# A change to a kernel

A Trainium2 kernel in raw Bass. Each change is traced through the code before it is run; then its result is given, and at the end why.

## The inputs

From the reference program:

~~~python
D_MODEL = 1024
BATCH = 1
SEQ = 512
DEPTH = 2
HEAD_DIM = 64
BLOCK = 128
A_Q_HEADS = 8
A_KV_HEADS = 2
A_WINDOW = 128
B_Q_HEADS = 8
B_KV_HEADS = 2
CMP_LEN = 32
CMP_STRIDE = 16
CMP_HIDDEN = 128
SLC_LEN = 64
N_SLC = 16
N_LOCAL_SLC = 2
B_WINDOW = 512
D_FF = 2816
CONV_WIDTH = 3
ROPE_THETA = 10000.0
EPS = 1e-6
TINY = 1e-30
A_WIDTH = A_Q_HEADS * HEAD_DIM
A_KV_WIDTH = A_KV_HEADS * HEAD_DIM
B_WIDTH = B_Q_HEADS * HEAD_DIM
B_KV_WIDTH = B_KV_HEADS * HEAD_DIM
N_NSA_GATES = 3 * B_Q_HEADS
IN_SIZES = (A_WIDTH, A_KV_WIDTH, A_KV_WIDTH,
            B_WIDTH, B_KV_WIDTH, B_KV_WIDTH, B_KV_WIDTH, B_KV_WIDTH, B_KV_WIDTH, B_KV_WIDTH,
            N_NSA_GATES, D_MODEL, D_MODEL)
IN_COLS = sum(IN_SIZES)
N_A_LAYERS = DEPTH // 2
N_B_LAYERS = DEPTH - N_A_LAYERS
DN_HEADS = 8
DN_HEAD_DIM = D_MODEL // DN_HEADS
DN_WIDTH = DN_HEADS * DN_HEAD_DIM
CONV_K = 4
DN_CHUNK = 64
DA_HEADS = 8
DA_HEAD_DIM = D_MODEL // (2 * DA_HEADS)
DA_V_DIM = 2 * DA_HEAD_DIM
Q_BLOCK = 128
def setup_inputs(seed=0):
    out = dict(first_inputs(seed))
    for name, value in second_inputs(seed + 1).items():
        if name != "x":
            out[name + "_2"] = value
    return out
def setup_inputs(seed=0):
    import zlib
    import numpy as np
    out = dict(_drawn_inputs(seed))
    spreads = {}
    factors = {'cmp_b1': 3.075,
     'ffn_conv_b': 3.242,
     'a_norm_w_2': 6.255,
     'b_lambda_2': 7.12,
     'b_subln_w_2': 6.424}
    for name, (base, spread) in spreads.items():
        noise = np.random.default_rng([zlib.crc32(name.encode()), seed]).standard_normal(out[name].shape)
        drawn = base * np.exp(spread * noise) if base else spread * noise
        out[name] = __import__('jax').numpy.asarray(drawn.astype(out[name].dtype))
    for name, factor in factors.items():
        out[name] = (out[name] * factor).astype(out[name].dtype)
    return out
~~~

## The kernel

This version passes the check below. Parts that the changes do not touch are left out, as marked.

~~~python
from contextlib import ExitStack, contextmanager
import math
import numpy as np
import concourse.bass as bass
from concourse import mybir
F32 = mybir.dt.float32
I32 = mybir.dt.int32
U32 = mybir.dt.uint32
F32R = mybir.dt.float32r
ALU = mybir.AluOpType
ACT = mybir.ActivationFunctionType
AX = mybir.AxisListType.X
P = 128
T = 512
NT = T // P
D = 1024
KD = D // P
LAYERS = 2
HD = 64
R = 8
HIGHS = 2
# ... lines 22 to 29 left out
SCALE = HD ** -0.5
# ... lines 31 to 34 left out
PAD = FIRST_SLOTS - LAYERS * sum(S_LAYER)
# ... lines 36 to 69 left out
class Sequence:
    def __init__(self, eng, settled, old, new, *channels):
        self.eng, self.settled, self.old, self.new = eng, settled, old, new
# ... lines 73 to 79 left out
    def step(self, mark=None, ch=None, inc=1):
        ch = ch or self.chief
        self.n[ch] = self.n.get(ch, 0) + inc
        if mark:
            self.new.marks[self.tag + mark] = {ch: (self.n[ch], [name for name, _ in self.loops])}
        return inc
# ... lines 86 to 88 left out
    def value(self, ch, n, loops, back=None):
# ... lines 90 to 105 left out
    def at(self, mark, of=None, back=None, first=False):
        counts = self.old.marks.get(self.tag + mark) or self.old.marks.get(mark)
        if counts is None:
            return 1
        ch = of or next(iter(counts))
        n, loops = counts[ch]
        return self.value(ch, n, [] if first else loops, back)
    def so_far(self, ch=None):
        ch = ch or self.chief
        return self.value(ch, self.n[ch], [name for name, _ in self.loops])
    def following(self, ch, plus=1):
# ... lines 117 to 135 left out
        for ch, n in self.n.items():
# ... lines 137 to 139 left out
    def count_of(self, tile, low, high):
        self.eng.sem_inc(self.settled, 1)
        return self.eng.value_load(tile, min_val=low, max_val=high)
def build(nc, ins, out, old, new):
    ctx = ExitStack()
    with ctx:
        def sb(name, shape, dt=F32):
            return ctx.enter_context(nc.sbuf_tensor(name, shape, dt))
        def semaphore(name):
            return ctx.enter_context(nc.semaphore(name))
        pe_done, act_done, dve_done, pool_done = (semaphore(n) for n in ("pe_done", "act_done", "dve_done", "pool_done"))
        slot_used = semaphore("slot_used")
        weights_cast, weights_split = semaphore("weights_cast"), semaphore("weights_split")
        settled = semaphore("settled")
        const_in, positions_in, gains_in, small_in, result_out = (
            semaphore(n) for n in ("const_in", "positions_in", "gains_in", "small_in", "result_out"))
        x_in = [semaphore(f"x_in{k}") for k in range(KD)]
        rows_gathered, rows_scattered, rows_written = (
            [semaphore(f"{n}{i}") for i in range(2)] for n in ("rows_gathered", "rows_scattered", "rows_written"))
        rows_back = [semaphore(f"rows_back{t}") for t in range(NT)]
        slot_in = [semaphore(f"slot_in{r}") for r in range(R)]
        expert_in = [[semaphore(f"expert_in{m}_{p}") for p in range(SLOTS_JOB)] for m in range(2)]
        (expert_used, expert_cast, expert_split, rows_turned, rows_high, rows_low, gate_silu, hidden_made,
         hidden_turned, hidden_high, hidden_low, output_out, gather_number, scatter_number) = (
            [semaphore(f"{n}{m}") for m in range(2)]
# ... lines 165 to 167 left out
        psum = ctx.enter_context(nc.psum_tensor("psum", [P, 8, 512], F32))
        const = sb("const", [P, CC_COLS])
        def cc(name):
            return const[:, CC[name][0]:CC[name][1]]
        ident, ones, perm = cc("ident"), cc("ones"), cc("perm")
# ... lines 173 to 188 left out
        ring_r = nc.alloc_sbuf_tensor_at("ring_rounded", [P, R * D], F32R, offset=nc.sbuf_base - 4 * R * D) \
            .rearrange("p (a c) -> p a c", a=R)
        x = sb("x", [P, KD, T])
        ARENA = 37464
        arena = sb("arena", [P, ARENA])
        arena_start = nc.sbuf_base - 4 * ARENA
        def rounded(name, part):
            tiles, cols = part.shape[1:]
            twin = nc.alloc_sbuf_tensor_at(name, [P, tiles * cols], F32R, offset=arena_start + 4 * part.offset)
            return twin.rearrange("p (a c) -> p a c", a=tiles)
        used = [0]
        def take(*dims):
# ... lines 201 to 204 left out
            part = arena[:, start:start + n]
            if len(dims) > 1:
                letters = "abcd"[:len(dims)]
                part = part.rearrange(f"p ({' '.join(letters)}) -> p {' '.join(letters)}",
# ... lines 209 to 216 left out
        sq = sigb
# ... lines 218 to 226 left out
        cosT, sinT, rs = take(T), take(T), take(T)
# ... lines 228 to 246 left out
        highs = rounded("highs", arena[:, ARENA - HIGHS * D:].rearrange("p (a c) -> p a c", a=HIGHS))
# ... lines 248 to 257 left out
        def two_highs(name, part):
            both_ = rounded(name, part.rearrange("p (a b) t -> p a (b t)", b=2))
            return [both_[:, i, :] for i in range(2)]
# ... lines 261 to 284 left out
        xh = rounded("x_part0", take(KD, T))
        xl = [rounded(f"x_low{k}", (take(T) if k < 4 else z_slot(k)).unsqueeze(1))[:, 0] for k in range(KD)]
        late = arena[:, late_start:late_start + 8 * T].rearrange("p (a t) -> p a t", t=T)
        kd_b, vb_b, X_b = ([take(T), late[:, 2 * n], late[:, 2 * n + 1]] for n in range(3))
        K_b, T1_b, tg_b = ([take(T) for _ in range(n)] for n in (3, 2, 2))
        lt_b, M_b = ([take(T), late[:, 6 + n]] for n in range(2))
        K0_b, dm_b, osq_b = (take(T) for _ in range(3))
# ... lines 292 to 295 left out
        zo_high = [rounded(f"zo_high{g}", q_of(g).unsqueeze(1))[:, 0] for g in range(DH)]
        zo_low = [rounded(f"zo_low{g}", z_of(g).unsqueeze(1))[:, 0] for g in range(DH)]
# ... lines 298 to 306 left out
        assert used[0] <= ARENA - HIGHS * D
        used[0] = 0
        sq3 = take(KD, T)
        kda = take(KD, T)
        vda = take(NT, D)
        qda = take(KD, T)
        oda = take(KD, T)
        osq = take(KD, T)
        xlow3 = take(KD, T)
        pda = take(6, T)
        ptd = take(2, T)
        rs3 = take(T)
# ... lines 319 to 326 stand in the diff
        sq4 = ehigh[:, 0:4].rearrange("p a (b t) -> p (a b) t", t=T)
        htm = ehigh[:, 4:8]
        yt = ehigh[:, 8:12]
        y2 = ew[:, 0:8].rearrange("p (a b) c -> p a b c", b=2)
        rs4 = ew[:, 8, 0:T]
        lg = take(NT, 36)
        rt_all = take(6 * NT, 32)
        rt = [rt_all[:, NT * i:NT * i + NT] for i in range(6)]
        rc = take(24, NT)
# ... lines 336 to 351 left out
        ew_r, ehigh_r = ([rounded(f"{name}_r{p}", part[:, p:p + 1])[:, 0] for p in range(SLOTS_JOB)]
                         for name, part in (("ew", ew), ("ehigh", ehigh)))
        xT_high_r, xT_low_r, hT_high_r, hT_low_r = (rounded(n, v) for n, v in (
# ... lines 355 to 360 left out
        CHAIN = [(j, kind, qt, [k for k in (qt - 1, qt) if k >= 0] if kind == "A" else list(range(qt + 1)))
                 for j in range(4) for qt in range(NT) for kind in ("A", "cmp", "slc", "win")]
        NP = len(CHAIN)
        KEYS = {"A": 0, "slc": 1, "win": 2}
        def bank_of_tile(r):
            return r if r < 5 else (r - 5) % 4
        def bank_before(r):
            return r - 5 if r < 9 else r - 4
        LAST_PAIR_LAST = (0, 1, 2, 4, 5, 6, 3, 7)
# ... lines 370 to 382 stand in the diff
            _, kind, _, kts = CHAIN[p]
            return NC if kind == "cmp" else P * len(kts)
        @blk.sync
        def _(sp):
            seq = Sequence(sp, settled, old, new, "dma_const", "dma_pos", "dma_gains", "dma_x", "dma_out", "dma_small")
            apart = SM["gains"][1]
            sp.dma_start(small[:, 0:apart], ins["small"][0][:, 0:apart]).then_inc(gains_in, 16)
            for k in range(KD):
                sp.dma_start(x[:, k, :], ins["xT"][:, k, :]).then_inc(x_in[k], 16)
# ... lines 392 to 399 left out
            for r in range(4, R):
# ... lines 401 to 403 left out
            def used(turn, r):
                sp.wait_ge(slot_used, turn * R + (r + 1))
            def fill(i0, i1):
                with sp.Fori(i0, i1) as i:
                    for r in range(R):
                        used(i, r)
                        sp.dma_start(ring[:, r, :], wstream[bass.ds(i * R + r, 1)]
                                     .rearrange("o p n -> (o p) n")).then_inc(slot_in[r], 16)
            def fill_experts(m):
# ... lines 413 to 423 left out
                first = expert(0)
# ... lines 425 to 456 left out
        def _(pool):
            seq = Sequence(pool, settled, old, new, "pool", "dma_g0", "dma_g1", "dma_y0", "dma_y1")
            pool.sem_inc(pool_done, seq.step(inc=16))
# ... lines 460 to 512 left out
            def at(table):
                return bass.IndirectOffsetOnAxis(ap=table, axis=0)
            for m in ("m0", "m1"):
                pool.wait_ge(dve_done, seq.at(f"{m}.start"))
                pool.sem_inc(settled, 1)
# ... lines 518 to 524 left out
                pool.wait_ge(slot_used, seq.at(f"{m}.ex.begin.pe", of="slot"))
# ... lines 526 to 530 left out
                def number(dst, table, job, numbered):
                    pool.sem_inc(settled, 1)
                    pool.tensor_copy(dst.bitcast(I32), table[:, bass.ds(job, 1)].bitcast(I32)).then_inc(numbered, 1)
                    pool.wait_ge(numbered, job + 1)
                    pool.sem_inc(settled, 1)
# ... lines 536 to 541 left out
                def scatter(job):
                    number(sidx, idx, job, scatter_number[mi])
                    pool.wait_ge(output_out[mi], job + 2)
                    pool.sem_inc(settled, 1)
# ... lines 546 to 565 left out
        def _(pe):
            seq = Sequence(pe, settled, old, new, "pe", "slot", "split_pe")
            pe.sem_inc(pe_done, seq.step(inc=64))
            pe.sem_inc(slot_used, seq.step(ch="slot", inc=R))
# ... lines 570 to 575 left out
            def slot():
# ... lines 577 to 579 left out
            def weights():
                c = seq.n["slot"]
                pe.wait_ge(weights_split, seq.following("split_pe"))
                seq.step(ch="split_pe")
                return highs[:, c % HIGHS, :], ring_r[:, c % R, :]
            def product(acc, lhs, rhs, start, stop):
                pe.matmul(acc, lhs[0], rhs[0], start=start, stop=False)
                pe.matmul(acc, lhs[0], rhs[1], start=False, stop=False)
                return pe.matmul(acc, lhs[1], rhs[0], start=False, stop=stop)
            def tile(stage, r, src, drained=act_done, first=None):
                if r >= 4:
                    pe.wait_ge(drained, seq.at(f"{stage}.d{r - 4}"))
                w = [v.rearrange("p (k c) -> p k c", c=P) for v in weights()]
                for k in range(KD):
                    if r == 0 and first:
                        pe.wait_ge(dve_done, seq.at(f"{first}.lo{k}"))
                    mm = product(psum[:, r % 4, :], [v[:, k, :] for v in w],
                                 [v[:, k, :] for v in src], k == 0, k == KD - 1)
                mm.then_inc(slot_used, seq.step(f"{stage}.t{r}", ch="slot"))
# ... lines 599 to 638 left out
            def idle_products(n, bank):
                for _ in range(n):
                    pe.matmul(psum[:, bank, :], ones, const[:, 0:512], start=True, stop=True)
# ... lines 642 to 676 left out
            for l in range(LAYERS):
              with seq.layer(l):
# ... lines 679 to 744 left out
                def turn(p):
                    _, kind, qt, kts = CHAIN[p]
# ... lines 747 to 757 left out
                def weigh(p):
                    j, kind, qt, kts = CHAIN[p]
                    cols_out = slice(0, P) if kind == "A" else slice(P, 2 * P)
                    first, last = kind in ("A", "cmp"), kind in ("A", "win")
# ... lines 762 to 997 left out
            for r in range(8):
# ... lines 999 to 1005 left out
                for k in range(KD):
                    if r == 0:
                        pe.wait_ge(dve_done, seq.at(f"zo.lo{k}"))
                    mm = product(psum[:, WO_BANK[r % 4], :], [v[:, k, :] for v in w], [zo_high[k], zo_low[k]],
                                 k == 0, k == KD - 1)
                mm.then_inc(slot_used, seq.step(f"wo.t{r}", ch="slot"))
            layer_norm_sums("l0", sq2, total2, (7, 1))
            def experts(m, xsrc):
# ... lines 1014 to 1016 left out
                for k in range(KD):
# ... lines 1018 to 1022 left out
                    if k == 3:
                        pe.matmul(psum[:, 5, NT:NT + 36], ones, bias_rows[:, int(m[1]), :], start=True, stop=True)
                        pe.wait_ge(act_done, seq.at(f"{stage}.rs"))
# ... lines 1026 to 1147 left out
            pe.sem_inc(settled, 1)
# ... lines 1149 to 1152 left out
            def scores2(u):
                hd_, qt = u // 4, u % 4
                if qt == 0:
                    pe.wait_ge(act_done, seq.at(f"qk.d{2 * hd_ + 1}"))
                if u >= 2:
                    pe.wait_ge(act_done, seq.at(f"a{u - 2}.e"))
                for s_ in range(2):
                    dims = slice(HD * s_, HD * s_ + HD)
                    pe.matmul(psum[:, 2 * (u % 2) + s_, 0:(qt + 1) * P], qda[dims, hd_, qt * P:(qt + 1) * P],
                              kda[dims, hd_, 0:(qt + 1) * P], start=True, stop=True) \
                        .then_inc(pe_done, seq.step(f"a{u}.S"))
            for r in range(2 * FIRST_HEADS):
# ... lines 1165 to 1172 left out
                w = [v.rearrange("p (k c) -> p k c", c=P) for v in weights()]
                for k in range(KD):
                    mm = product(psum[:, bank_of[r], :], [v[:, k, :] for v in w], [v[:, k, :] for v in x_parts],
                                 k == 0, k == KD - 1)
                mm.then_inc(slot_used, seq.step(f"qk.t{r}", ch="slot"))
            fill_weights = []
            def fill_step(i):
                n, k = i // KD, i % KD
                if k == 0:
                    pe.wait_ge(act_done, seq.at(f"qk.d{2 * FIRST_HEADS + n - 2}"))
                    fill_weights[:] = [v.rearrange("p (k c) -> p k c", c=P) for v in weights()]
                mm = product(psum[:, (5, 7)[n % 2], :], [v[:, k, :] for v in fill_weights],
                             [v[:, k, :] for v in x_parts], k == 0, k == KD - 1)
                if k == KD - 1:
                    mm.then_inc(slot_used, seq.step(f"qk.t{2 * FIRST_HEADS + n}", ch="slot"))
            def turn2(u):
                pe.wait_ge(dve_done, seq.at(f"a{u}.p"))
                if u:
                    pe.wait_ge(act_done, seq.at(f"a{u - 1}.t"))
                for i in range(u % 4 + 1):
                    mm = pe.transpose(psum[:, 4, i * P:(i + 1) * P], pda[:, 2 * (u % 3), i * P:(i + 1) * P], ident)
                mm.then_inc(pe_done, seq.step(f"a{u}.T"))
            def weigh2(u):
# ... lines 1196 to 1211 stand in the diff
                    scores2(u + 2)
                steps = list(range(done, done + FILL[u]))
                done += FILL[u]
# ... lines 1215 to 1232 stand in the diff
        def _(act):
            seq = Sequence(act, settled, old, new, "act", "dma_h0", "dma_h1", "dma_b0", "dma_b1", "dma_b2", "dma_b3", "cast", "stream_act")
            seq.step(ch="stream_act", inc=R)
            act.sem_inc(act_done, seq.step(inc=64))
            for mi in range(2):
                act.sem_inc(output_out[mi], 1)
            def meet(stage):
                seq.note(f"{stage}.begin.act")
                act.wait_ge(act_done, seq.so_far())
                act.wait_ge(pe_done, seq.at(f"{stage}.begin.pe"))
                act.wait_ge(slot_used, seq.at(f"{stage}.begin.pe", of="slot"))
                act.wait_ge(dve_done, seq.at(f"{stage}.begin.dve"))
            def cast_weights(passed_over=0):
                r, value = seq.arrival("stream_act")
                act.wait_ge(slot_in[r], value)
                act.wait_ge(slot_used, seq.following("stream_act", -1 - passed_over))
                act.activation(highs[:, r % HIGHS, :], ring[:, r, :], ACT.Copy) \
                    .then_inc(weights_cast, seq.step(ch="cast"))
                seq.step(ch="stream_act")
            def high(stage, k, dst, src):
                act.wait_ge(dve_done, seq.at(f"{stage}.h{k}"))
                act.activation(dst[:, k, :], src[:, k, :], ACT.Copy) \
                    .then_inc(act_done, seq.step(f"{stage}.hi{k}"))
            def highs_of(stage, dst, src):
                for k in range(KD):
                    act.activation(dst[:, k, :], src[:, k, :], ACT.Copy) \
                        .then_inc(act_done, seq.step(f"{stage}.hi{k}"))
            def logs_and_exponentials():
                act.preload_act_table_set("natural_log_exp_and_others")
            def first_weights(high):
                for dst in high:
                    r, value = seq.arrival("stream_act")
                    act.wait_ge(slot_in[r], value)
                    act.activation(dst, ring[:, r, :], ACT.Copy) \
                        .then_inc(weights_cast, seq.step(ch="cast"))
                    seq.step(ch="stream_act")
            def highs_and_squares(stage, arrived, gain):
                for k in range(KD):
                    arrived(k)
                    act.activation(oab8_r[:, k, :], x[:, k, :], ACT.Copy, scale=gain[:, k:k + 1]) \
                        .then_inc(act_done, seq.step(f"{stage}.hi{k}"))
                    act.activation(sq[:, k, :], x[:, k, :], ACT.Square).then_inc(act_done, seq.step(f"{stage}.sq{k}"))
            def rstd(stage, div=D, eps="eps", bank=7):
                act.wait_ge(pe_done, seq.at(f"{stage}.ss"))
                act.activation(rs, psum[:, bank, :], ACT.Ln, bias=cc(eps), scale=1.0 / div) \
                    .then_inc(act_done, seq.step(f"{stage}.ln"))
                act.wait_ge(act_done, seq.so_far())
                act.activation(rs, rs, ACT.Exp, scale=-0.5).then_inc(act_done, seq.step(f"{stage}.rs"))
# ... lines 1281 to 1283 left out
            for l in range(LAYERS):
              with seq.layer(l):
# ... lines 1286 to 1301 left out
                for r in range(2, NFM):
# ... lines 1303 to 1308 left out
                    if r == 3:
                        act.wait_ge(pe_done, seq.at("n1.cols"))
                        act.activation(token_rs, psum[:, 7, 0:NT], ACT.Copy).then_inc(act_done, seq.step())
# ... lines 1312 to 1319 left out
                for kv in range(2):
                    act.wait_ge(slot_used, seq.at(f"cmp.u{kv}"))
                    act.activation(hid[:, kv, :], psum[:, 1 + kv, 0:2 * NC], ACT.Gelu_apprx_tanh,
                                        bias=sm("b1")[:, kv:kv + 1]).then_inc(act_done, seq.step(f"cmp.hid{kv}"))
# ... lines 1324 to 1332 left out
                def exps(p):
                    j, kind, _, _ = CHAIN[p]
# ... lines 1335 to 1337 left out
                    for g in range(2):
# ... lines 1339 to 1342 left out
                        act.activation(pbuf[:, u, 0:width(p)], psum[:, u, 0:width(p)], ACT.Exp, bias=c[:, 1, :],
                                       scale=SCALE, accum_out=c[:, 2, :]).then_inc(act_done, seq.step(f"h{p}.e"))
                def evict(p):
# ... lines 1346 to 1353 left out
                    act.activation(dst, src, ACT.Copy).then_inc(act_done, seq.step(f"h{p}.t"))
                def heads_out(q):
                    j, _, qt, _ = CHAIN[4 * q + 3]
# ... lines 1357 to 1362 left out
                act.wait_ge(slot_used, seq.at("tm.s3"))
                for t in (3, 0, 1, 2):
                    act.activation(values[:, :, t, :], psum[:, 4 + t, 0:3 * P].rearrange("p (b c) -> p b c", b=3), ACT.Copy,
                                   scale=token_rs[:, t:t + 1]).then_inc(act_done, seq.step())
                    act.activation(gate[:, t, :], psum[:, 4 + t, GATE_C:TM_COLS], ACT.Exp, scale=minus_token_rs[:, t:t + 1]) \
                        .then_inc(act_done, seq.step(f"tm.e{t}"))
                for p in range(0, NP, 2):
# ... lines 1370 to 1377 left out
                    if p % 4 == 2:
                        n = p // 4
                        act.wait_ge(slot_used, seq.at(f"gates.t{n}"))
# ... lines 1381 to 1385 left out
                for k in LAST_PAIR_LAST:
# ... lines 1387 to 1391 left out
                    act.activation(oab8_r[:, k, :], outs[:, k // 4, k % 4, :], ACT.Copy) \
                        .then_inc(act_done, seq.step(f"oab.hi{k}"))
# ... lines 1394 to 1405 left out
                for r in range(8):
                    act.wait_ge(slot_used, seq.at(f"out.t{r}"))
                    act.activation(oab8[:, r, :], psum[:, r % 4, :], ACT.Square) \
                        .then_inc(act_done, seq.step(f"n2.sq{r}"))
                    if r == 0:
                        logs_and_exponentials()
                    act.activation(y[:, r, :], psum[:, r % 4, :], ACT.Copy).then_inc(act_done, seq.step(f"out.d{r}"))
# ... lines 1413 to 1416 left out
                    if r == 6:
                        first_weights(up_high[2:4])
                        cast_weights(4)
                rstd("n2")
                cast_weights(4)
# ... lines 1422 to 1427 left out
                def high_g(k):
                    act.wait_ge(dve_done, seq.at(f"up.f{k}"))
                    act.activation(g_high(k), g_ff[:, k, :], ACT.Copy) \
                        .then_inc(act_done, seq.step(f"down.hi{k}"))
                for r in range(2, 2 * PAIRS):
                    if r == 3 or r >= 5:
                        cast_weights()
# ... lines 1435 to 1439 left out
                act.wait_ge(slot_used, seq.at(f"up.t{2 * PAIRS - 1}"))
                for k in range(PAIRS):
                    if k + HIGHS < PAIRS:
                        cast_weights()
                    for n in LATE_HIGHS[k]:
                        if n >= EARLY + 8:
                            act.wait_ge(slot_used, seq.at(f"down.t{n - EARLY - 8}"))
                        high_g(n)
                    if k == PAIRS - HIGHS - 2:
                        logs_and_exponentials()
                passed = PAD if l == LAYERS - 1 else 0
                seq.step(ch="stream_act", inc=passed)
                first_weights(next_high)
                if l + 1 < LAYERS:
                    cast_weights(4)
                for c in (7, 0, 1, 2, 3, 4, 5, 6):
                    if c == 6:
                        act.wait_ge(slot_used, seq.at(f"down.t{PAIRS - 1}"))
                    else:
# ... lines 1459 to 1468 stand in the diff
            def layer_norm(stage, which, sq_, rs_, banks=(7, 6)):
                for k in range(KD):
                    act.wait_ge(dve_done, seq.at(f"{stage}.c{k}"))
                    act.activation(sq_[:, k, :], x[:, k, :], ACT.Square) \
                        .then_inc(act_done, seq.step(f"{stage}.sq{k}"))
                act.wait_ge(pe_done, seq.at(f"{stage}.ss"))
                act.activation(rs_, psum[:, banks[1], :], ACT.Ln, bias=cc("lneps"), scale=1.0 / D) \
                    .then_inc(act_done, seq.step())
                act.wait_ge(act_done, seq.so_far())
                act.activation(rs_, rs_, ACT.Exp, scale=-0.5).then_inc(act_done, seq.step(f"{stage}.rs"))
                for k in range(KD):
                    if k == 4 and stage in ROUTED:
                        act.wait_ge(pe_done, seq.at(f"{ROUTED[stage]}.rc"))
                        act.activation(s2("ab")[:, 0:NT + 36], psum[:, 5, 0:NT + 36], ACT.Copy)                             .then_inc(act_done, seq.step(f"{stage}.rc"))
                    act.wait_ge(dve_done, seq.at(f"{stage}.n{k}"))
                    act.activation(x[:, k, :], x[:, k, :], ACT.Identity, bias=norm_rows[:, 2 * which + 1, k:k + 1],
                                   scale=norm_rows[:, 2 * which, k:k + 1]).then_inc(act_done, seq.step(f"{stage}.x{k}"))
# ... lines 1486 to 1489 left out
            for k in range(KD):
                act.wait_ge(dve_done, seq.at(f"L{LAYERS - 1}.n4.x{k}"))
                act.activation(xh[:, k, :], x[:, k, :], ACT.Copy).then_inc(act_done, seq.step(f"xdn.hi{k}"))
            def decay_terms():
# ... lines 1494 to 1499 left out
                act.activation(sc[:, 3, 0:8], s2("alog"), ACT.Exp).then_inc(act_done, seq.step())
                act.wait_ge(dve_done, seq.at("ab.abs"))
                act.activation(sc[:, 2, :], sc[:, 1, :], ACT.Exp, scale=-1.0).then_inc(act_done, seq.step())
                act.wait_ge(act_done, seq.so_far())
                act.activation(sc[:, 2, :], sc[:, 2, :], ACT.Ln, bias=cc("one")).then_inc(act_done, seq.step("ab.sp"))
            act.wait_ge(dve_done, seq.at("dn.zeros"))
            def dn_out(n):
                act.wait_ge(slot_used, seq.at(f"dn.t{n}"))
                if n >= 24:
                    act.activation(z_of(n - 24), psum[:, DN_BANK[n], :], ACT.Copy).then_inc(act_done, seq.step(f"dn.d{n}"))
# ... lines 1510 to 1524 left out
            def norm_square(m):
# ... lines 1526 to 1528 left out
                act.activation(norm_sq[m % 4], (q_of, k_of)[m % 2](m // 2), ACT.Square) \
                    .then_inc(act_done, seq.step(f"nq{m}.sq"))
            def norm_scale(which):
                logs_and_exponentials()
                for m in which:
                    act.wait_ge(pe_done, seq.at(f"nq{m}.ss"))
                    act.activation(norm_sq[m % 4], psum[:, norm_bank(m), :], ACT.Ln, bias=cc("eps")) \
                        .then_inc(act_done, seq.step(f"nq{m}.ln"))
                act.wait_ge(act_done, seq.so_far())
                for m in which:
                    act.activation(norm_sq[m % 4], norm_sq[m % 4], ACT.Exp, scale=-0.5) \
                        .then_inc(act_done, seq.step(f"nq{m}.rs"))
            for n in range(24):
# ... lines 1542 to 1548 left out
                if n >= 6 and n % 6 < 2:
                    first = 4 * (n // 6 - 1) + 2 * (n % 6)
                    norm_square(first)
                    norm_square(first + 1)
                if n == 6:
                    act.wait_ge(pe_done, seq.at("ab.gc"))
                    act.activation(bg[:, GC, :], psum[:, 5, 0:32], ACT.Copy).then_inc(act_done, seq.step("ab.gcc"))
                    act.activation(bg[:, EL, :], psum[:, 5, 32:64], ACT.Exp).then_inc(act_done, seq.step("ab.el"))
                    act.activation(sc[:, 4, :], psum[:, 5, 0:32], ACT.Exp).then_inc(act_done, seq.step("ab.egc"))
                    act.wait_ge(dve_done, seq.at("ab.dif"))
                    act.activation(bg[:, EKD, :], sc[:, 5, :], ACT.Exp).then_inc(act_done, seq.step("ab.ekd"))
            def row_exp(g):
# ... lines 1561 to 1563 left out
                act.activation(eg_b, psum[:, 6, :], ACT.Exp).then_inc(act_done, seq.step(f"d{g}.egb"))
            def decay(g):
                act.wait_ge(dve_done, seq.at(f"d{g}.masked"))
                act.activation(dm_b, dm_b, ACT.Exp).then_inc(act_done, seq.step(f"d{g}.dec"))
            def level_out(g, lev):
# ... lines 1569 to 1571 left out
                act.activation(T1_b[lev % 2], psum[:, 0, :], ACT.Copy).then_inc(act_done, seq.step(f"d{g}.Ts{lev}"))
            def new_values(g, t):
# ... lines 1574 to 1576 left out
                act.activation(vn_b, psum[:, 3, 0:P], ACT.Copy).then_inc(act_done, seq.step(f"d{g}.vn{t}"))
            def out_square(g):
                act.wait_ge(pe_done, seq.at(f"d{g}.o{NT - 1}"))
                act.activation(osq_b, psum[:, 4 + g % 2, :], ACT.Square).then_inc(act_done, seq.step(f"d{g}.osq"))
            def out_log(g):
# ... lines 1582 to 1584 left out
                act.activation(osq_b, psum[:, 1, :], ACT.Ln, bias=cc("eps"), scale=1.0 / P) \
                    .then_inc(act_done, seq.step(f"d{g}.ln"))
            def out_scale(g):
                act.wait_ge(act_done, seq.at(f"d{g}.ln"))
                act.activation(osq_b, osq_b, ACT.Exp, scale=-0.5).then_inc(act_done, seq.step(f"d{g}.ors"))
            def zo_hi(g):
                act.wait_ge(dve_done, seq.at(f"d{g}.z"))
                act.activation(zo_high[g], z_of(g), ACT.Copy).then_inc(act_done, seq.step(f"zo.hi{g}"))
# ... lines 1593 to 1645 left out
            def experts(m, which):
# ... lines 1647 to 1661 left out
                act.activation(rc[:, 9, :], rc[:, 8, :], ACT.Exp).then_inc(act_done, seq.step(f"{m}.e2"))
# ... lines 1663 to 1667 left out
                def cast(p, landed):
                    act.wait_ge(expert_in[mi][p], landed)
                    act.activation(ehigh_r[p], ew[:, p, :], ACT.Copy).then_inc(expert_cast[mi], 1)
                def rows_out(job):
                    act.wait_ge(rows_turned[mi], job + 1)
                    act.activation(xT_high_r.rearrange("p k c -> p (k c)"), psum[:, 0:2, :].rearrange("p b c -> p (b c)"),
                                   ACT.Copy).then_inc(rows_high[mi], 1)
# ... lines 1675 to 1713 left out
                for t in range(NT):
                    act.wait_ge(dve_done, seq.at(f"{m}.yt{t}"))
                    act.activation(sq4[:, 0:2, :].rearrange("p a t -> p (a t)"), yt[:, t, :], ACT.Copy,
# ... lines 1717 to 1720 left out
                layer_norm(m, which, sq4, rs4, (7, 1))
            experts("m0", 1)
            act.sem_inc(settled, 1)
            for half in range(2):
                for _ in range(4):
                    cast_weights()
                act.wait_ge(slot_used, seq.at(f"vda{half}.s3"))
                for t in range(NT):
                    act.activation(vda[:, t, 512 * half:512 * half + 512], psum[:, 4 * half + t, :], ACT.Copy) \
# ... lines 1730 to 1732 left out
            def qk_out(r):
                bank = bank_of[r] if r < 2 * FIRST_HEADS else (5, 7)[r % 2]
                dst, hd_ = QK_TILES[r]
                act.wait_ge(slot_used, seq.at(f"qk.t{r}"))
                act.activation(dst[:, hd_, :], psum[:, bank, :], ACT.Copy).then_inc(act_done, seq.step(f"qk.d{r}"))
                cast_weights()
# ... lines 1739 to 1741 left out
            act.wait_ge(dve_done, seq.at("lam.s"))
            act.activation(lam[:, 132:134], lam[:, 130:132], ACT.Exp).then_inc(act_done, seq.step("lam.e"))
            def exps2(u):
# ... lines 1745 to 1747 left out
                    act.wait_ge(pe_done, seq.at(f"a{u - 3}.T"))
                c = dcols[:, u % 4, :]
                for s_ in range(2):
                    act.activation(pda[:, 2 * (u % 3) + s_, 0:w], psum[:, 2 * (u % 2) + s_, 0:w], ACT.Exp,
                                   bias=c[:, 2 + s_:3 + s_], scale=SCALE, accum_out=c[:, 4 + s_:5 + s_]) \
                        .then_inc(act_done, seq.step(f"a{u}.e"))
            def head_out(hd_):
                act.wait_ge(pe_done, seq.at(f"a{4 * hd_ + 3}.o"))
# ... lines 1756 to 1766 stand in the diff
            for u in range(NU):
                if 1 < u + 1 < NU:
                    exps2(u + 1)
                w = (u % 4 + 1) * P
                act.wait_ge(pe_done, seq.at(f"a{u}.T"))
                if u >= 2:
                    act.wait_ge(pe_done, seq.at(f"a{u - 2}.o"))
# ... lines 1774 to 1793 stand in the diff
        def _(dve):
            seq = Sequence(dve, settled, old, new, "dve", "split", "stream_dve")
            seq.step(ch="stream_dve", inc=R)
            dve.sem_inc(dve_done, seq.step(inc=64))
            def split_weights(n, of=None):
                for i in range(n):
                    c = seq.n["stream_dve"]
                    high = highs[:, c % HIGHS, :] if of is None else of[i]
                    dve.wait_ge(weights_cast, seq.following("split"))
                    dve.tensor_tensor(ring_r[:, c % R, :], ring[:, c % R, :], high.bitcast(F32), ALU.subtract).then_inc(weights_split, seq.step(ch="split"))
                    seq.step(ch="stream_dve")
            def meet(stage):
# ... lines 1806 to 1808 left out
                dve.wait_ge(slot_used, seq.at(f"{stage}.begin.pe", of="slot"))
                dve.wait_ge(act_done, seq.at(f"{stage}.begin.act"))
            def low(stage, k, dst, src, hi):
                dve.wait_ge(act_done, seq.at(f"{stage}.hi{k}"))
                dve.tensor_tensor(dst[:, k, :], src[:, k, :], hi[:, k, :].bitcast(F32), ALU.subtract) \
                    .then_inc(dve_done, seq.step(f"{stage}.lo{k}"))
            def low_of(stage, k, gain):
                dve.wait_ge(act_done, seq.at(f"{stage}.hi{k}"))
                dve.scalar_tensor_tensor(h_r[:, k, :], x[:, k, :], gain[:, k:k + 1], oab8_r[:, k, :].bitcast(F32),
                                         ALU.mult, ALU.subtract).then_inc(dve_done, seq.step(f"{stage}.lo{k}"))
            def residual_and_lows(stage, dst, src, gain, low_k):
                dve.wait_ge(act_done, seq.at(f"{stage}.rs"))
                for k in range(KD + 2):
                    if k < KD:
                        dve.scalar_tensor_tensor(dst[:, k, :], src(k), gain[:, k:k + 1], rs, ALU.mult, ALU.mult) \
# ... lines 1824 to 1830 left out
            def sum_of_squares(stage, src, order=range(KD), which=None):
                for n, k in enumerate(order):
                    if which is not None and n not in which:
                        continue
                    dve.wait_ge(act_done, seq.at(f"{stage}.sq{k}"))
# ... lines 1836 to 1841 left out
            def add_up(acc, src, k, first=0):
                if k == first + 1:
                    dve.tensor_tensor(acc, src(first), src(k), ALU.add).then_inc(dve_done, seq.step())
# ... lines 1845 to 1847 left out
            def make_angles():
# ... lines 1849 to 1853 left out
                dve.tensor_scalar(ang, pf, cc("invf"), None, ALU.mult).then_inc(dve_done, seq.step())
# ... lines 1855 to 1859 left out
                dve.tensor_scalar(turns, turns, MAGIC, None, ALU.subtract).then_inc(dve_done, seq.step())
# ... lines 1861 to 1883 left out
            for l in range(LAYERS):
              with seq.layer(l):
# ... lines 1886 to 1914 left out
                dve.wait_ge(act_done, seq.at("n1.rs"))
                for r in range(NFM):
                    dve.wait_ge(slot_used, seq.at(f"fm.t{r}"))
# ... lines 1918 to 1935 left out
                def maxima(p):
                    j, kind, qt, _ = CHAIN[p]
# ... lines 1938 to 1962 left out
                def normalise(p):
                    j, kind, qt, _ = CHAIN[p]
# ... lines 1965 to 2048 left out
                for r in range(2 * PAIRS):
                    pair, half = r // 2, r % 2
# ... lines 2051 to 2077 left out
                passed = PAD if l == LAYERS - 1 else 0
# ... lines 2079 to 2129 left out
            def step(*args, mark=None, op=None):
                op(*args).then_inc(dve_done, seq.step(mark))
                dve.wait_ge(dve_done, seq.so_far())
# ... lines 2133 to 2316 left out
            def add_mix(stage, r, ps):
                dve.scalar_tensor_tensor(x[:, r, :], x[:, r, :], ALPHA, ps, ALU.mult, ALU.add) \
                    .then_inc(dve_done, seq.step(f"{stage}.r{r}"))
# ... lines 2320 to 2340 left out
            def experts(m):
# ... lines 2342 to 2445 left out
                def split(p, value):
                    dve.wait_ge(expert_cast[mi], value)
                    TT(ew_r[p], ew[:, p, :], ehigh_r[p].bitcast(F32), ALU.subtract).then_inc(expert_split[mi], 1)
                def rows_rest(job):
                    dve.wait_ge(rows_high[mi], job + 1)
                    TT(xT_low_r.rearrange("p k c -> p (k c)"), psum[:, 0:2, :].rearrange("p b c -> p (b c)"),
                       xT_high_r.rearrange("p k c -> p (k c)").bitcast(F32), ALU.subtract).then_inc(rows_low[mi], 1)
# ... lines 2453 to 2455 left out
                def hidden_rest(job):
                    dve.wait_ge(hidden_high[mi], job + 1)
                    TT(hT_low_r.rearrange("p f c -> p (f c)"), psum[:, 6, :],
                       hT_high_r.rearrange("p f c -> p (f c)").bitcast(F32), ALU.subtract).then_inc(hidden_low[mi], 1)
# ... lines 2460 to 2494 left out
                if m == "m0":
                    split_weights(2)
# ... lines 2497 to 2499 left out
            lp = s2("lam").rearrange("p (a b d) -> p a b d", a=2, b=2)
            step(lam[:, 0:128].rearrange("p (a d) -> p a d", a=2), lp[:, :, 0, :], lp[:, :, 1, :], ALU.mult,
                 op=dve.tensor_tensor)
            dve.tensor_reduce(lam[:, 130:132], lam[:, 0:128].rearrange("p (a d) -> p a d", a=2), AX, ALU.add) \
                .then_inc(dve_done, seq.step("lam.s"))
            split_weights(7 + 2 * FIRST_HEADS)
            dve.wait_ge(act_done, seq.at("lam.e"))
            step(lam[:, 134:135], lam[:, 133:134], lam[:, 132:133], ALU.subtract, op=dve.tensor_tensor)
            step(lam[:, 134:135], lam[:, 134:135], -LAM_INIT, None, ALU.add, op=dve.tensor_scalar)
            step(lam[:, 135:136], s2("subln"), 1.0 - LAM_INIT, None, ALU.mult, op=dve.tensor_scalar)
            def maxima2(u):
# ... lines 2511 to 2514 left out
                dve.tensor_tensor(banks[:, :, w - P:w], banks[:, :, w - P:w], rows(cc("causal"), 2), ALU.add) \
# ... lines 2516 to 2521 left out
            def combine(u):
                w = (u % 4 + 1) * P
                dve.wait_ge(act_done, seq.at(f"a{u}.e"))
                c = dcols[:, u % 4, :]
                p0, p1 = pda[:, 2 * (u % 3), 0:w], pda[:, 2 * (u % 3) + 1, 0:w]
                dve.reciprocal(c[:, 6:8], c[:, 4:6]).then_inc(dve_done, seq.step())
                dve.wait_ge(dve_done, seq.so_far())
                dve.tensor_tensor(c[:, 8:9], c[:, 7:8], lam[:, 134:135], ALU.mult) \
                    .then_inc(dve_done, seq.step())
                dve.tensor_scalar(p0, p0, c[:, 6:7], None, ALU.mult).then_inc(dve_done, seq.step())
# ... lines 2532 to 2537 stand in the diff
            for u in range(NU):
                if 1 < u + 1 < NU:
# ... lines 2540 to 2556 stand in the diff
                if r < KD - 1:
                    add_up(total3, lambda k: x[:, k, :], r)
                    seq.note("l1.acc")
            layer_norm("l1", rs3)
            experts("m1")
def constants():
    c = np.zeros((P, CC_COLS), np.float32)
    def put(name, a):
        c[:, CC[name][0]:CC[name][1]] = a
    i = np.arange(P)
    put("ident", np.eye(P))
    put("ones", np.ones((P, P)))
# ... lines 2569 to 2591 left out
    put("eps", EPS)
# ... lines 2593 to 2613 left out
def lay_out(a):
# ... lines 2615 to 2624 left out
        slots.append(by_token(np.concatenate([va, vsb, vwb, gn], axis=1)))
# ... lines 2626 to 2628 left out
        slots.append(np.concatenate([ba, bb], axis=2))
# ... lines 2630 to 2667 left out
    ln = np.stack([a[n][l] for l in range(LAYERS) for n in ("ln_mix_g_2", "ln_mix_b_2", "ln_ffn_g_2", "ln_ffn_b_2")])
# ... lines 2669 to 2691 left out
    for _ in range(3):
# ... lines 2693 to 2702 left out
~~~

## The check

Each version is built for the chip and then run in the instruction-level simulator with its race detector on. The run must end, and the outputs must be finite and agree with the reference within bounds. A version can fail by a data race, a semaphore race, a deadlock, NaN or inf, wrong values, a read of memory that it has not written, or a refusal by the build. The simulator fills memory that was never written with NaN and refuses most reads of bytes that still belong to an earlier tile.

## Change 1, to the kernel above

~~~diff
--- before.py
+++ after.py
@@ -319,8 +319,11 @@
         total3 = pda[:, 0]
         lam = take(160)
         dcols = take(4, 16)
-        sq3_r, oda_r, kda_r, xlow3_r = (rounded(n, v) for n, v in (
-            ("sq3_r", sq3), ("oda_r", oda), ("kda_r", kda), ("xlow3_r", xlow3)))
+        sq3_r, xlow3_r = (rounded(n, v) for n, v in (
+            ("sq3_r", sq3), ("xlow3_r", xlow3)))
+        kda_r, oda_r = ([rounded(f"{name}_r{k}", part[:, k:k + 1])[:, 0] for k in range(KD)]
+                        for name, part in (("kda", kda), ("oda", oda)))
+        wo2_high = two_highs("wo2_high", sq3[:, 0:4])
         used[0] = 0
         ew = take(SLOTS_JOB, D)
         ehigh = take(SLOTS_JOB, D)
@@ -370,13 +373,14 @@
         NU = 8 * NT
         FIRST_HEADS = 3
         QK_TILES = [(dst, hd) for hd in range(8) for dst in (kda, qda)]
-        FILL = [4 if u < 8 else 3 for u in range(24)] + [0] * 8
+        FILL = [4 if u % 5 == 0 and u < 25 else 3 if u < 25 else 0 for u in range(32)]
         FILL_DONE = {}
         for _u in range(NU):
             for _i in range(sum(FILL[:_u]), sum(FILL[:_u + 1])):
                 if _i % KD == KD - 1:
                     FILL_DONE.setdefault(_u, []).append(_i // KD)
-        SUMS = [(0, 0), (1, 1), (2, 5), (3, 7), (4, 2), (5, 3), (6, 4), (7, 6)]
+        WO2_BANK = [5, 7, 0, 1, 2, 3, 5, 4]
+        WO2_EARLY = {u: [(0, u - 25), (1, u - 25)] for u in range(25, 31)}
         TURNS = [(QA + j, fm[:, QA + j]) for j in range(4)] + [(KA, keys_r[:, 0])] \
             + [(QB + j, turned_q[:, j]) for j in range(4)] + [(KS, keys_r[:, 1]), (KW, keys_r[:, 2])]
         def width(p):
@@ -1196,16 +1200,29 @@
                 hd_, qt = u // 4, u % 4
                 pe.wait_ge(act_done, seq.at(f"a{u}.t"))
                 if qt == 0 and hd_:
-                    pe.wait_ge(act_done, seq.at(f"dan.in{hd_ - 1}"))
+                    pe.wait_ge(act_done, seq.at(f"dan.ln{hd_ - 1}"))
                 for i in range(qt + 1):
                     mm = pe.matmul(psum[:, 6, qt * P:(qt + 1) * P], vda[:, i, hd_ * P:(hd_ + 1) * P],
                                    ptd[:, u % 2, i * P:(i + 1) * P], start=(i == 0), stop=(i == qt))
                 mm.then_inc(pe_done, seq.step(f"a{u}.o"))
-            def sums_of(which):
-                for hd_, bank in which:
-                    pe.wait_ge(act_done, seq.at(f"dan.sq{hd_}"))
-                    pe.matmul(psum[:, bank, :], ones, osq[:, hd_, :], start=True, stop=True) \
-                        .then_inc(pe_done, seq.step(f"dan.ss{hd_}"))
+            def head_sum(hd_):
+                pe.wait_ge(act_done, seq.at(f"dan.in{hd_}"))
+                pe.matmul(psum[:, 6, :], ones, osq[:, hd_, :], start=True, stop=True) \
+                    .then_inc(pe_done, seq.step(f"dan.ss{hd_}"))
+            wo2_weights = []
+            def wo2_begin(high):
+                c = seq.n["slot"] + len(wo2_weights)
+                for i in range(2):
+                    seq.step(ch="split_pe")
+                pe.wait_ge(weights_split, seq.so_far("split_pe"))
+                for i in range(2):
+                    pair = (highs[:, (c + i) % HIGHS, :] if high is None else high[i], ring_r[:, (c + i) % R, :])
+                    wo2_weights.append([v.rearrange("p (k c) -> p k c", c=P) for v in pair])
+            def wo2_step(r, k):
+                pe.wait_ge(dve_done, seq.at(f"oo.lo{k}"))
+                pe.sem_inc(settled, 1)
+                return product(psum[:, WO2_BANK[r], :], [v[:, k, :] for v in wo2_weights[r]],
+                               [kda_r[k], oda_r[k]], k == 0, k == KD - 1)
             done = 0
             for u in range(NU):
                 if u + 2 < NU:
@@ -1215,18 +1232,32 @@
                 for i in steps[:-1]:
                     fill_step(i)
                 turn2(u)
+                if u % 4 == 1 and u > 4:
+                    head_sum(u // 4 - 1)
                 for i in steps[-1:]:
                     fill_step(i)
                 if u:
                     weigh2(u - 1)
-            sums_of(SUMS[:4])
             weigh2(NU - 1)
-            sums_of(SUMS[4:])
-            pe.wait_ge(act_done, seq.at("dan.rs0"))
-            idle_products(6, 4)
+            head_sum(7)
+            wo2_begin(None)
+            wo2_begin(wo2_high)
+            for k in range(8):
+                for r in range(4):
+                    mm = wo2_step(r, k)
+                    if k == KD - 1:
+                        mm.then_inc(slot_used, seq.step(f"wo2.t{r}", ch="slot"))
             pe.sem_inc(settled, 1)
-            for r in range(8):
-                tile("wo2", r, (kda_r, oda_r), drained=dve_done, first="oo")
+            for r in range(4, 8):
+                if r == 4:
+                    pe.wait_ge(act_done, seq.at(f"a{NU - 1}.e"))
+                if r == 6:
+                    pe.wait_ge(dve_done, seq.at("wo2.d0"))
+                w = [v.rearrange("p (k c) -> p k c", c=P) for v in weights()]
+                for k in range(KD):
+                    mm = product(psum[:, WO2_BANK[r], :], [v[:, k, :] for v in w],
+                                 [kda_r[k], oda_r[k]], k == 0, k == KD - 1)
+                mm.then_inc(slot_used, seq.step(f"wo2.t{r}", ch="slot"))
             layer_norm_sums("l1", sq3, total3)
             experts("m1", x)
         @blk.scalar
@@ -1459,10 +1490,10 @@
                         act.wait_ge(pe_done, seq.at(f"down.c{c}"))
                     act.activation(sq[:, c, :], psum[:, c, :], ACT.Square) \
                         .then_inc(act_done, seq.step(f"n4.sq{c}"))
+                if l + 1 == LAYERS:
+                    cast_weights(4 + passed)
                 rstd("n4")
                 cast_weights(4 + passed)
-                if l + 1 == LAYERS:
-                    cast_weights(4 + passed)
             def da_high(k):
                 act.wait_ge(act_done, seq.at(f"m0.x{k}"))
                 act.activation(sq3_r[:, k, :], x[:, k, :], ACT.Copy).then_inc(act_done, seq.step(f"xda.hi{k}"))
@@ -1756,11 +1787,17 @@
                 act.activation(oda[:, hd_, :], psum[:, 6, :], ACT.Copy).then_inc(act_done, seq.step())
                 act.activation(osq[:, hd_, :], psum[:, 6, :], ACT.Square).then_inc(act_done, seq.step(f"dan.sq{hd_}"))
                 seq.note(f"dan.in{hd_}")
-            def logs_of(which):
-                for hd_, bank in which:
-                    act.wait_ge(pe_done, seq.at(f"dan.ss{hd_}"))
-                    act.activation(osq[:, hd_, :], psum[:, bank, :], ACT.Ln, bias=cc("eps"), scale=1.0 / P) \
-                        .then_inc(act_done, seq.step())
+            def head_log(hd_):
+                act.wait_ge(pe_done, seq.at(f"dan.ss{hd_}"))
+                act.activation(osq[:, hd_, :], psum[:, 6, :], ACT.Ln, bias=cc("eps"), scale=1.0 / P) \
+                    .then_inc(act_done, seq.step(f"dan.ln{hd_}"))
+            def head_exp(hd_):
+                act.wait_ge(act_done, seq.at(f"dan.ln{hd_}"))
+                act.activation(osq[:, hd_, :], osq[:, hd_, :], ACT.Exp, scale=-0.5) \
+                    .then_inc(act_done, seq.step(f"dan.rs{hd_}"))
+            def head_high(hd_):
+                act.wait_ge(dve_done, seq.at(f"dan.o{hd_}"))
+                act.activation(kda_r[hd_], oda[:, hd_, :], ACT.Copy).then_inc(act_done, seq.step(f"oo.hi{hd_}"))
             exps2(0)
             exps2(1)
             qk_out(2 * FIRST_HEADS - 1)
@@ -1774,20 +1811,26 @@
                 act.activation(ptd[:, u % 2, 0:w], psum[:, 4, 0:w], ACT.Copy).then_inc(act_done, seq.step(f"a{u}.t"))
                 if u and u % 4 == 0:
                     head_out(u // 4 - 1)
+                if u > 4 and u % 4 == 1:
+                    head_log(u // 4 - 1)
+                if u > 4 and u % 4 == 2:
+                    head_exp(u // 4 - 1)
+                if u == 31:
+                    for k_ in range(6):
+                        head_high(k_)
                 for n in FILL_DONE.get(u, ()):
                     qk_out(2 * FIRST_HEADS + n)
-            logs_of(SUMS[:4])
+                if u == 25:
+                    first_weights(wo2_high)
             head_out(7)
-            logs_of(SUMS[4:])
-            act.wait_ge(act_done, seq.so_far())
-            for hd_ in range(8):
-                act.activation(osq[:, hd_, :], osq[:, hd_, :], ACT.Exp, scale=-0.5) \
-                    .then_inc(act_done, seq.step(f"dan.rs{hd_}"))
-            for k in range(KD):
-                act.wait_ge(dve_done, seq.at(f"dan.o{k}"))
-                act.activation(kda_r[:, k, :], oda[:, k, :], ACT.Copy).then_inc(act_done, seq.step(f"oo.hi{k}"))
-            for _ in range(8 - HIGHS):
-                cast_weights()
+            head_high(6)
+            head_log(7)
+            head_exp(7)
+            head_high(7)
+            cast_weights(2)
+            cast_weights(2)
+            cast_weights()
+            cast_weights()
             layer_norm("l1", 2, sq3, rs3)
             experts("m1", 3)
         @blk.vector
@@ -2532,6 +2575,14 @@
                 dve.wait_ge(dve_done, seq.so_far())
                 dve.scalar_tensor_tensor(p0, p1, c[:, 8:9], p0, ALU.mult, ALU.add) \
                     .then_inc(dve_done, seq.step(f"a{u}.p"))
+            def head_low(k):
+                dve.wait_ge(act_done, seq.at(f"oo.hi{k}"))
+                dve.tensor_tensor(oda_r[k], oda[:, k, :], kda_r[k].bitcast(F32), ALU.subtract) \
+                    .then_inc(dve_done, seq.step(f"oo.lo{k}"))
+            def head_scale(hd_):
+                dve.wait_ge(act_done, seq.at(f"dan.rs{hd_}"))
+                dve.scalar_tensor_tensor(oda[:, hd_, :], oda[:, hd_, :], lam[:, 135:136], osq[:, hd_, :],
+                                         ALU.mult, ALU.mult).then_inc(dve_done, seq.step(f"dan.o{hd_}"))
             maxima2(0)
             maxima2(1)
             split_weights(1)
@@ -2540,17 +2591,19 @@
                     maxima2(u + 1)
                 combine(u)
                 split_weights(len(FILL_DONE.get(u - 1, ())))
-            for hd_ in range(8):
-                dve.wait_ge(act_done, seq.at(f"dan.rs{hd_}"))
-                dve.scalar_tensor_tensor(oda[:, hd_, :], oda[:, hd_, :], lam[:, 135:136], osq[:, hd_, :],
-                                              ALU.mult, ALU.mult).then_inc(dve_done, seq.step(f"dan.o{hd_}"))
-            for k in range(KD):
-                low("oo", k, oda_r, oda, kda_r)
+                if u == 26:
+                    split_weights(2, of=wo2_high)
+                if u > 4 and u % 4 == 3:
+                    head_scale(u // 4 - 1)
+            for k_ in range(7):
+                head_low(k_)
+            head_scale(7)
+            head_low(7)
             for r in range(8):
                 dve.wait_ge(slot_used, seq.at(f"wo2.t{r}"))
-                add_mix("l1", r, psum[:, r % 4, :])
+                add_mix("l1", r, psum[:, WO2_BANK[r], :])
                 seq.note(f"wo2.d{r}")
-                if r < 8 - HIGHS:
+                if r < 4:
                     split_weights(1)
                 if 0 < r < KD - 1:
                     dve.wait_ge(dve_done, seq.at(f"l1.r{r}"))
~~~

### Trace

1. Hunks in order.
 - Aliases: `kda_r`, `oda_r` become lists of eight views. `wo2_high` is two rounded views over `sq3[:, 0:4]`.
 - `FILL` is respread. `SUMS` goes; `WO2_BANK = [5, 7, 0, 1, 2, 3, 5, 4]` arrives. `WO2_EARLY` has no printed reader.
 - PE: `weigh2` waits `dan.ln`. `head_sum` writes bank 6. `wo2_begin`/`wo2_step` run tiles 0 to 3 with k outermost, then tiles 4 to 7. `idle_products(6, 4)` goes.
 - ACT, layer end: one `cast_weights(4 + passed)` moves ahead of `rstd("n4")`.
 - ACT, heads: `head_log`, `head_exp`, `head_high` per head, `first_weights(wo2_high)` at u=25, then four casts.
 - DVE: `head_low`, `head_scale`, `split_weights(2, of=wo2_high)` at u=26, new banks, `r < 4`.

2. Does `FILL` still produce ten tiles? u = 0, 5, 10, 15, 20 give 4 each and the other twenty give 3, so 20 + 60 = 80 steps. Tiles end at u = 2, 4, 7, 9, 12, 14, 17, 19, 22, 24. `scores2` for head 3 (u=12, issued in trip 10) needs `qk.d7`, ended at 4. Head 7 (u=28, issued in trip 26) needs `qk.d15`, ended at 24. Heads 4, 5 and 6 need tiles ended at 9, 14 and 19, and are issued in trips 14, 18 and 22. All are early enough.

3. Can a fill tile starve for weights? Tile 2 begins at step 16, in trip 5. Its weights are cast by `qk_out(6)` at ACT trip 2 and split at DVE trip 3. Tile 3 begins at step 24, trip 7; cast at 4, split at 5. Tile 9 begins at step 72, trip 22; tile 7 ended at 19, split at 20. None waits on a later trip.

4. Counts of casts and splits for wo2. Before the change the tail had `8 - HIGHS` = 6 casts and 6 splits, so the fill tiles' calls already cover wo2 slots 0 and 1. Now: `first_weights` 2 plus four casts = 6, and splits 2 + 4 = 6. Order on DVE: trip 25 splits slot 1 (tile 9 ended at 24), trip 26 splits slots 2 and 3 from `wo2_high`. ACT casts slot 1 in trip 24 and slots 2, 3 in trip 25. The two sequences agree.

5. Highs reuse. A plain cast of slot c waits for slot c-2 used (plus = -1). With `cast_weights(2)`, slot 4 waits for slot 0 and slot 5 for slot 1, exactly the last holders of those parities, since slots 2 and 3 went elsewhere. Slots 6 and 7 wait for 4 and 5. On PE, `c = seq.n["slot"] + len(wo2_weights)` gives N and N+2, and after four slot steps `weights()` reads N+4. The `split_pe` steps also total eight.

6. `wo2_high` lies over `sq3`, the high part of x. Are its readers finished at ACT trip 25? ACT has just passed `qk.t15` in `qk_out(15)`, trip 24, the last fill product; the Trainium skill's TensorE page says matmuls complete in program order, so every earlier read of `sq3_r` is over too. Later, layer norm writes `sq3` only after `l1.c{k}`, which depends on the wo2 sums. DVE reads follow `weights_cast`, PE reads follow `weights_split`. No overlap.

7. Bank 6, the riskiest sharing. Head 0: `weigh2(3)` in PE trip 4, `head_out(0)` in ACT trip 4 waits `a3.o` and reads it. In PE trip 5 `head_sum(0)` waits `dan.in0`, a note after both reads, then overwrites. `head_log(0)` waits `dan.ss0`. `weigh2(4)`, qt 0, waits `dan.ln0`. Middle and last: u=29 gives head 6, `weigh2(28)` waits `dan.ln6`; head 7 follows the loop. Every handover of the bank has a wait, as the PSUM page requires for two engines in one bank.

8. Could those waits form a cycle? ACT trip 5 needs `a5.T` and `a3.o`, then `head_log(0)` needs `dan.ss0`, which PE issues after `turn2(5)`; that needs `a5.p` and `a4.t`. `weigh2(4)` comes after, and ACT needs `a4.o` only in trip 6. `head_scale(0)`, DVE trip 7, needs `dan.rs0` from ACT trip 6, whose own needs are `a6.p` and `a4.o`. Acyclic.

9. Tail. PE: `weigh2(31)` needs `a31.t`; ACT then does six `head_high` (`dan.o5` came in DVE trip 27), `head_out(7)` after `a31.o`, `head_high(6)` after `dan.o6` (DVE trip 31). PE `head_sum(7)` needs `dan.in7`. ACT `head_log(7)`, `head_exp(7)`. DVE `head_low(0..6)`, `head_scale(7)` on `dan.rs7`, then `head_low(7)` on `oo.hi7`. PE finishes k=7 on `oo.lo7`, increments slots 0 to 3. ACT casts 4 and 5; DVE splits 4 at r=0, 5 at r=1; cast 6 needs t4, split 6 sits at r=2, where t2 is already given; split 7 at r=3 needs t5. PE tile 6 needs `wo2.d0`. It ends.

10. Are the wo2 banks drained? Banks 5 and 7: `qk.d14`, `qk.d15` precede `oo.hi0` on ACT, which precedes `oo.lo0`, on which PE waits. Banks 0 and 1: `a30.e`, issued in ACT trip 29, likewise. Banks 2 and 3: explicit `a31.e`. Bank 5 again: `wo2.d0`. Bank 4: `a31.t`, waited in `weigh2(31)`. DVE drains with the same `WO2_BANK[r]`. The removed idle products only wrote bank 4, and the `dan.rs0` wait served them alone.

11. In-place data. `kda[:, 7]` is overwritten by `head_high(7)` after ACT passed `a31.T`, later on PE than all scores. `head_low(k)` overwrites `oda[:, k]` after `oo.hi{k}`. `osq[:, h]` is rewritten after `dan.ss{h}` and read by DVE after `dan.rs{h}`. `total3` over `pda[:, 0]` is written at r=1, after wo2.t1, hence after `turn2(30)`. Ordered.

12. The moved cast at the last layer. Its highs slot needs the end of the down slots, and ACT has passed `down.t{PAIRS - 1}` in the preceding loop. Its `slot_in` depends on eight slots earlier, which may include PAD slots; where PE counts those is left out. Stream order is unchanged, and no printed line makes PE's padding depend on `n4.rs`.

13. Operands. ACT and DVE write F32R views in SBUF, PE reads them; `wo2_high[i]` is 1024 wide like a ring slot. `settled` gets 32 more increments; no printed line waits on it. Other uses of `kda_r` in left-out lines cannot be seen.

14. Weighing: no fault found. The riskiest access is the bank 6 overwrite by `head_sum`, closed by the `dan.in` and `dan.ln` waits. Residual doubt sits in the moved cast and the unseen padding. The forecast is a pass.

Verdict before the run: it passes the check (chance of passing: 85 in 100).

### Result

The version passed the check.

## Why change 1 passed

A near version read memory that it had not written, or went out of bounds:

~~~text
RuntimeError: Attempt to read data for sbuf tensor kda_r0_87 (id: 50) accessed memory that's potentially conflicting with
  - arena (line 147, 
~~~

From that version to this one:

~~~diff
--- before.py
+++ after.py
@@ -1816,6 +1816,7 @@
                 if u > 4 and u % 4 == 2:
                     head_exp(u // 4 - 1)
-                if u > 8 and u % 4 == 0:
-                    head_high(u // 4 - 2)
+                if u == 31:
+                    for k_ in range(6):
+                        head_high(k_)
                 for n in FILL_DONE.get(u, ()):
                     qk_out(2 * FIRST_HEADS + n)
~~~

The easiest place to break is the list of writers of `kda_r`. `head_low(k_)` reads `kda_r[k]` for all eight heads. In this version `for k_ in range(6): head_high(k_)` at `u == 31`, then `head_high(6)` and `head_high(7)`, write all eight, each ahead of its own read: each posts `oo.hi{k}`, on which its `head_low` waits.

The near version called `head_high(u // 4 - 2)` for `u > 8 and u % 4 == 0`. That runs at u = 12, 16, 20, 24 and 28, for heads 1 to 5. Head 0 would need u = 8, which `u > 8` shuts out, so nothing wrote `kda_r[0]`. No wait caught it: with no mark `oo.hi0`, `at` takes `if counts is None: return 1`, and `act_done` starts from an increment of 64, so the wait passes at once.

The message fits: the read of `kda_r0_87` meets bytes that belong to `arena`, the tensor under that name, where `kda` lies. The message does not name the instruction; likely it is `head_low(0)`, since the products with `kda_r[0]` wait for its `oo.lo0`.

The rule that a read needs a write under its own name is inferred from the message and from the check's refusal of bytes that still belong to an earlier tile. That a missing mark gives a wait for 1 comes from the code. The near version on a chip: not run.

The trace in hindsight. The forecast was right. Step 9 decided it: it lists six `head_high` calls, then `head_high(6)`, and `head_low(7)` on `oo.hi7`; with `head_high(7)`, which only step 11 names, that makes eight writers for eight readers. It took the waits as proof, though, and never noted that a missing mark would pass silently through `return 1`; step 14 put the main risk elsewhere. Recounted and right: 80 fill steps, with tiles ending in trips 2, 4, 7 up to 24; six casts and six splits; `dan.o5` in trip 27. Step 5 rested on the left-out body of `following`, and steps 12 and 13 on left-out lines. The pass settles, for the simulator, the padding doubt of step 12 and the unseen uses of `kda_r` in step 13.

To carry over. When a loop over all heads is replaced by calls under conditions on the trip number, list the heads that the conditions reach and match them with the reads; here a head without a writer also has no mark, and its wait falls back to 1 and holds nothing back.
